# A change to a kernel

A Trainium2 kernel in raw Bass. Each change is traced through the code before it is run; then its result is given, and at the end why.

## The inputs

From the reference program:

~~~python
D_MODEL = 1024
BATCH = 1
SEQ = 128
DEPTH = 1
DEC_BATCH = 1
DEC_SEQ = 512
PAST_LEN = 256
GRID_W = 64
HEAD_DIM = 64
GROUP_W = D_MODEL // 4
D_MIX = 4 * GROUP_W
H_A = GROUP_W // HEAD_DIM
DK_A = HEAD_DIM
DV_A = HEAD_DIM
W_A = H_A * HEAD_DIM
H_B = GROUP_W // HEAD_DIM
DK_B = HEAD_DIM
DV_B = HEAD_DIM
W_B = H_B * HEAD_DIM
H_C = GROUP_W // HEAD_DIM
DK_C = HEAD_DIM
DV_C = HEAD_DIM
W_C = H_C * HEAD_DIM
W_D = GROUP_W
GDN_CONV = 5
HYENA_CONV = 3
HYENA_ORDER = 2
CHUNK = 64
HGRN_CHUNK = 16
POS_BANDS = 16
POS_DIM = 1 + 2 * POS_BANDS
FILTER_HIDDEN = 64
HYENA_TARGET = 1e-2
HYENA_FAST_DECAY = 0.3
HYENA_SLOW_DECAY = 1.5
N_EXPERTS = 64
TOP_K = 8
D_EXPERT = 128
D_SHARED = 128
ROUTED_SCALE = 2.5
EPS = 1e-6
IN_SIZES = (W_A, W_A, W_A, W_A, 2 * H_A, 2 * H_A,
            W_B, W_B, W_B, 2 * W_B,
            W_C, W_C, W_C, W_C, 2 * H_C, 2 * H_C,
            3 * W_D)
N_IN = 4 * W_A + 4 * H_A + 5 * W_B + 4 * W_C + 4 * H_C + 3 * W_D
~~~

The reference program's inputs, by name, type and shape:

~~~text
x_prompt: float32 [1, 128, 1024]
x_sample: float32 [1, 512, 1024]
c: float32 [1, 1024]
state_gdn: float32 [1, 1, 2, 4, 64, 64]
state_hgrn: float32 [1, 1, 2, 4, 64, 64]
state_mlstm_c: float32 [1, 1, 2, 4, 64, 64]
state_mlstm_n: float32 [1, 1, 2, 4, 64]
state_mlstm_m: float32 [1, 1, 2, 4]
c_ctx: float32 [1024]
norm1_g: float32 [1, 1024]
norm2_g: float32 [1, 1024]
w_mod: float32 [1, 1024, 6144]
b_mod: float32 [1, 6144]
w_in: float32 [1, 1024, 4128]
gdn_conv: float32 [1, 5, 768]
gdn_a_log: float32 [1, 2, 4]
gdn_dt_bias: float32 [1, 2, 4]
gdn_norm_g: float32 [1, 64]
hgrn_lb_logits: float32 [1, 2, 256]
hgrn_norm_g: float32 [1, 64]
mlstm_f_bias: float32 [1, 2, 4]
mlstm_norm_g: float32 [1, 64]
hyena_conv: float32 [1, 3, 768]
filt_w1: float32 [1, 33, 64]
filt_b1: float32 [1, 64]
filt_w2: float32 [1, 64, 64]
filt_b2: float32 [1, 64]
filt_w3: float32 [1, 64, 1024]
filt_freq: float32 [1, 64]
hyena_d: float32 [1, 2, 256]
w_out: float32 [1, 1024, 1024]
router_w: float32 [1, 1024, 64]
router_bias: float32 [1, 64]
exp_w_gate: float32 [1, 64, 1024, 128]
exp_w_up: float32 [1, 64, 1024, 128]
exp_w_down: float32 [1, 64, 128, 1024]
sh_w_gate: float32 [1, 1024, 128]
sh_w_up: float32 [1, 1024, 128]
sh_w_down: float32 [1, 128, 1024]
final_g: float32 [1024]
~~~

## The kernel

This version passes the check below. Parts that the changes do not touch are left out, as marked.

~~~python
import concourse.bass as bass
from concourse import mybir
from contextlib import ExitStack
import numpy as np
P = 128
D = 1024
KT = D // P
NT = 5
TOK = NT * P
SMP = 512
GW = 64
NE = 64
TOPK = 8
HD = 64
# ... lines 15 to 21 stand in the diff
BIG = 1e30
TINY = 2.0 ** -63
IN_OFF = dict(qa=0, ka=256, va=512, ga=768, ab=1024, qb=1040, ib=1296, gb=1552, fb=1808,
              qc=2320, kc=2576, vc=2832, oc=3088, fi=3344, ud=3360)
CONST = ["ident", "ones", "blk", "strict", "run", "big", "after"]
CONST_W = dict(ident=P, ones=P, blk=P, strict=2 * LV * P, run=2 * (LV + 1) * P, big=2 * P, after=2 * P)
def shape_constants():
    a = np.arange(P)
    row, col = a[:, None], a[None, :]
    strict, run = np.zeros((P, 2, LV, P)), np.zeros((P, 2, LV + 1, P))
    for l in range(LV):
# ... lines 33 to 36 left out
        mid = (col // (2 * s)) * 2 * s + s
        first = col < mid
# ... lines 39 to 42 left out
    after = np.stack([row > col, row < col], 1)
# ... lines 44 to 59 left out
    def split_dft(length):
        n, half = 2 * length, length // 2
        fwd, inv = [], []
        g = np.arange(half)[None, :]
        for odd in range(2):
            t = (2 * np.arange(half) + odd)[:, None]
            th, mid = 2 * np.pi * ((t * g) % n) / n, np.pi * (t % 4) / 2
# ... lines 67 to 71 left out
        def tiles(parts):
            both = np.stack([m for _, m in sorted(parts, key=lambda kv: kv[0])])
# ... lines 74 to 77 left out
    def positions(length):
# ... lines 79 to 83 left out
        feats = np.concatenate([tn[:, None], np.cos(ang), -np.sin(ang)], 1)
        deltas = np.abs(np.linspace(np.log(1e-2) / 1.5, np.log(1e-2) / 0.3, MW))
        dec = np.exp(-tn[:, None] * deltas[None, :])
        order = np.concatenate([np.arange(0, length, 2), np.arange(1, length, 2)]) if length == SMP else np.arange(length)
        return feats[order], dec[order]
    (fa, da), (fb, db) = positions(SMP), positions(P)
    feats = np.ascontiguousarray(np.concatenate([fa, fb], 0).T).astype(np.float32)
# ... lines 91 to 100 stand in the diff
    ALU = mybir.AluOpType
    ACT = mybir.ActivationFunctionType
    AX = mybir.AxisListType
    def spread(ap, axis, n):
        shape = list(ap.shape)
        shape.insert(axis, n)
        return ap.unsqueeze(axis).to_broadcast(shape)
    ctx = ExitStack()
    with ctx:
# ... lines 110 to 112 left out
        def sem(name):
            stage_sems.append(nc.alloc_semaphore(name=name))
            return stage_sems[-1]
# ... lines 116 to 119 left out
            def done(self, ins):
                self.n += 1
                ins.then_inc(self.sem, 1)
                self.eng.wait_ge(self.sem, self.n)
        PS = ctx.enter_context(nc.psum_tensor("PS", [P, 8, 512], F))
        cst = sb("cst", sum(CONST_W.values()))
        at, off = {}, 0
# ... lines 127 to 129 left out
        ident, ones, blk = at["ident"], at["ones"], at["blk"]
# ... lines 131 to 133 left out
        after = at["after"].rearrange("p (d n) -> p d n", d=2)
# ... lines 135 to 143 left out
        def part(start, words):
            return arena[:, start:start + words]
        x_at, y_at, r1_at, r2_at, r3_at = region(5120), region(5120), region(15360), region(19300), region(1536)
# ... lines 147 to 170 left out
        x_in = [sem(f"x_then_{n}_in") for n in ("rows", "prm", "lb")]
# ... lines 172 to 205 left out
        GROUPS = [("qa", 0, "f"), ("ka", 0, "f"), ("va", 0, "f"), ("ib", 0, "t"), ("fb", 0, "t"), ("fb", MW, "t"),
# ... lines 207 to 231 left out
        rows = part(r2_at + 16700, 768)
# ... lines 233 to 258 left out
        FIRST = []
        for _, t, _ in UNITS:
# ... lines 261 to 265 left out
        used = {k: 0 for k in pool_area}
        def scratch(where, words):
            a, n = pool_area[where]
            used[where] += words
            assert used[where] <= n, (where, used[where])
            return part(a + used[where] - words, words)
# ... lines 272 to 288 left out
        def halves_of(d, n):
            s, out = 1 << n, []
            for m in range(P // (2 * s)):
                first, second = slice(2 * s * m, 2 * s * m + s), slice(2 * s * m + s, 2 * s * (m + 1))
# ... lines 293 to 345 left out
         m_otaken, m_staken) = (sem("m_" + n) for n in
# ... lines 347 to 356 left out
        def halves(ap, l):
# ... lines 358 to 363 left out
        def key_query_parts(d, l):
            s, out = 64 >> l, []
            for m in range(P // (2 * s)):
                first, second = slice(2 * s * m, 2 * s * m + s), slice(2 * s * m + s, 2 * s * (m + 1))
# ... lines 368 to 404 left out
        with nc.Block() as block:
            @block.sync
            def _(sp):
# ... lines 408 to 424 left out
                def load_w_in(n):
                    name, extra, _ = GROUPS[n]
# ... lines 427 to 462 left out
                for n in range(3, len(GROUPS)):
                    free = outputs_before(n - 2)
# ... lines 465 to 1559 left out
            def _(act):
# ... lines 1561 to 1697 left out
                def inverse_out(i, n, x):
                    act.wait_ge(g_lv2, lev(i, n, x))
                    whole = heads(PS[:, bank_b(x), :])
# ... lines 1701 to 1706 left out
                def turned_out(i, n, x):
                    act.wait_ge(g_tr, rev(i, n, x))
                    turned = heads(PS[:, bank_a(x), :])
# ... lines 1710 to 1813 left out
            def _(pool):
# ... lines 1815 to 2012 left out
        (o_w, o_x, o_rw, o_rb, o_fg, o_scl, o_gd, o_gr, o_gt, o_ps, o_mul, o_x1, n2_sq, n2_mean, n2_root, n2_xn, n2_tr, n2_s,
         n2_p, r_ps, r_sig, r_g, b_ps, b_cp) = (sem("o_" + n) for n in
         "w x rw rb fg scl gd gr gt ps mul x1 sq mean root xn tr s p rps rsig rg bps bcp".split())
        mask = part(r1_at, NT * NE).rearrange("p (t n) -> p t n", t=NT)
        h2 = xn
# ... lines 2018 to 2027 stand in the diff
        eu = [w[:, 1024:2048].rearrange("p (k f) -> p k f", k=KT) for w in ew]
        ed = [w[:, 2048:3072] for w in ew]
        sact, sup, shid = (part(a, TOK) for a in (r2_at + 4096, r2_at + 4736, r2_at + 5376))
        keep = [r2_at + 17408]
        def kept(words):
# ... lines 2033 to 2041 stand in the diff
        token_col = [kept(1).bitcast(U32) for _ in range(2)]
        pair_col = [kept(1).bitcast(U32) for _ in range(2)]
# ... lines 2044 to 2050 stand in the diff
            assert taken[0] <= r1_at + 8192
            return part(taken[0] - words, words)
        off = scratch((NT + 1) * NE).rearrange("p (t n) -> p t n", t=NT + 1)
# ... lines 2054 to 2070 stand in the diff
        back = [part(r1_at + 1024 * i, 1024) for i in range(GB)]
        CHOICES = (0, 4, 1, 5, 2, 6, 3, 7)
        fjunk = part(r2_at + 12288, 1024)
        m_idx, m_cnt, m_off, m_hi, m_at, m_bl, m_tab, m_ecol, m_erow, m_exp, m_tok, m_beq = (
            sem("m_" + n) for n in "idx cnt off hi at bl tab ecol erow exp tok beq".split())
        f_own, g_pe, g_dve, g_sum, g_step = (sem("z_" + n) for n in "own pe dve sum step".split())
# ... lines 2077 to 2083 stand in the diff
        e_out = [sem(f"e_out{j}") for j in range(U)]
# ... lines 2085 to 2101 stand in the diff
            @block.sync
            def _(sp):
                sp.dma_start(part(r2_at + 8228, 512), T["dfts"][:, 4096:4608]).then_inc(f_dft, 16)
# ... lines 2105 to 2122 left out
                sp.dma_start(fin_row, T["final_g"].rearrange("(a n) -> a n", a=1).to_broadcast([P, D])).then_inc(o_fg, 16)
# ... lines 2124 to 2129 left out
                sp.dma_start(ed[1], T["sh_w_down"].rearrange("a f d -> f (a d)")).then_inc(s_w, 16)
                sp.dma_start(index, T["index"]).then_inc(m_idx, 16)
                h2_tokens = T["h2_rows"].rearrange("(t a) c -> t (a c)", a=4)
                def load_block(e, j):
# ... lines 2134 to 2165 stand in the diff
                        was_t, was_k = (n - GB) // TOPK, CHOICES[(n - GB) % TOPK]
                        if was_k == 0:
# ... lines 2168 to 2179 left out
            def _(pe):
# ... lines 2181 to 2387 left out
                def table(t):
                    if t == 0:
                        pe.wait_ge(m_off, NT + 1)
# ... lines 2391 to 2396 left out
                def shared_down(n):
# ... lines 2398 to 2400 left out
                    if n >= 4:
# ... lines 2402 to 2412 stand in the diff
                table(0)
# ... lines 2414 to 2423 left out
                row_transpose(8)
# ... lines 2425 to 2431 stand in the diff
                pe.wait_ge(m_slots, 2)
                for g in range(4):
                    mm = pe.matmul(PS[:, 7, COLS * g:COLS * g + COLS], spread_ident[g].rearrange("p a s -> p (a s)"), slots, start=True, stop=True)
                mm.then_inc(m_rows, 1)
                def transpose_x(b, j, fetched):
                    pe.wait_ge(e_x[j], fetched)
# ... lines 2438 to 2482 stand in the diff
                        pe.wait_ge(g_in[n % GB], 16 * (n // GB + 1))
                        if k == 4:
                            pe.wait_ge(g_diag, t + 1)
# ... lines 2486 to 2492 stand in the diff
                        mm.then_inc(g_pe, 1)
            @block.vector
            def _(dve):
                dve_order = Steps(dve, "dve_order2")
                MAGIC = 12582912.0
                for n, t in enumerate(TAP_ORDER):
# ... lines 2499 to 2512 left out
                def sums_differences(o, j):
                    dve.wait_ge(c_odd, 2 * o + j + 1)
                    first, second = prods[j][:, 0], prods[j][:, 1]
# ... lines 2516 to 2551 left out
                def products(o, j):
                    dve.wait_ge(c_sd, 2 * o + 2)
                    dve.wait_ge(f_h1, j + 1)
                    first, second = prods[j][:, 0], prods[j][:, 1]
# ... lines 2556 to 2588 left out
                def gated(o, s, pt):
                    col = 4 * s + 2 * o + pt
# ... lines 2591 to 2671 left out
                for g in range(4):
                    i = dve.tensor_copy(spread_ident[g], spread(ident[:, 32 * g:32 * g + 32], 1, 4))
                i.then_inc(m_slots, 1)
# ... lines 2675 to 2690 stand in the diff
                    dve_order.done(dve.tensor_tensor(b[:, NE:], a[:, NE:], a[:, NE - s:2 * NE - s], ALU.add))
                    a, b = b, a
                    s *= 2
# ... lines 2694 to 2708 stand in the diff
                dve_order.done(i)
# ... lines 2710 to 2712 left out
                dve_order.done(dve.tensor_scalar(hi, hi, MAGIC, None, ALU.add))
                dve.tensor_scalar(hi, hi, -MAGIC, None, ALU.add).then_inc(m_hi, 1)
# ... lines 2715 to 2717 left out
                for t in range(NT):
                    if t >= 2:
                        dve.wait_ge(m_tab, t - 1)
                    dve.tensor_tensor(at_block[t % 2][:, :, :], spread(iota[:, 0:COLS], 1, TOPK),
                                      spread(hi[:, t * TOPK:(t + 1) * TOPK], 2, COLS), ALU.is_equal).then_inc(m_beq, 1)
                    dve.tensor_tensor(at_slot[t % 2][:, :, :], spread(iota, 1, TOPK),
# ... lines 2724 to 2735 stand in the diff
                dve.tensor_scalar(token_row, halved, -MAGIC, None, ALU.add).then_inc(m_tok, 1)
                dve.tensor_scalar(slots, halved, -MAGIC, 4.0, ALU.add, ALU.mult).then_inc(m_slots, 1)
                dve.tensor_scalar(pair_row, PS[:, 6, 0:COLS], float(TOPK * TOK), None, ALU.add).then_inc(m_tok, 1)
                dve.wait_ge(m_rows, 1)
                dve.tensor_scalar(quarter_row, PS[:, 7, 0:4 * COLS].rearrange("p (g c) -> p c g", g=4), quarter_no, None,
                                  ALU.add).then_inc(m_quart, 1)
                def turn_x(b):
                    j = b % U
                    dve.wait_ge(e_x[j], fetched(b))
                    if b >= 2:
                        dve.wait_ge(e_gu, b - 1)
                    dve.transpose(xT[j % 2].rearrange("p k (g s) -> p g k s", s=32),
                                  xg[j].rearrange("p g (i k) -> p g k i", i=32)).then_inc(e_turn, 1)
                def hidden(b, j, first=False):
                    dve.wait_ge(e_silu, b + 1)
                    if not first:
                        dve.wait_ge(e_ps, b - 1)
                    dve.tensor_tensor(hid[j % 2], gact[j % 2], PS[:, j % 2, P:2 * P], ALU.mult).then_inc(e_hid, 1)
                def gates_of(t):
                    if t:
                        dve.wait_ge(g_of, t)
                    dve_order.done(dve.tensor_tensor(chosen, spread(D1[:, t, :], 1, TOPK), spread(d8[:, t, :], 2, NE), ALU.is_equal))
                    dve_order.done(dve.tensor_tensor(chosen, chosen, spread(gate[:, t, :], 1, TOPK), ALU.mult))
                    dve.tensor_reduce(gate_of[:, t, :], chosen, AX.X, ALU.add).then_inc(g_of, 1)
                def own(t):
# ... lines 2761 to 2783 stand in the diff
                    dve.wait_ge(f_sq2, t + 1)
                    dve.tensor_scalar(sumsq[:, t:t + 1], sumsq[:, t:t + 1], 1.0 / D, EPS, ALU.mult, ALU.add).then_inc(f_mn, 1)
# ... lines 2786 to 2819 left out
            def _(act):
# ... lines 2821 to 2928 left out
                def silu(b, j, first=False):
                    act.wait_ge(e_gu, b + 1)
                    if not first:
                        act.wait_ge(e_hid, b - 1)
                    act.activation(gact[j % 2], PS[:, j % 2, 0:P], ACT.Silu).then_inc(e_silu, 1)
                def take_y(b, j, free=None):
                    act.wait_ge(e_ps, b + 1)
                    if free is not None:
                        act.wait_ge(e_out[j], free)
                    act.activation(yb[j].rearrange("p (h n) -> p h n", h=2), PS[:, 4 + 2 * (j % 2):6 + 2 * (j % 2), :],
                                   ACT.Copy).then_inc(e_y, 1)
                act.wait_ge(s_hid, 1)
# ... lines 2941 to 2965 stand in the diff
                    i.then_inc(g_diag, 1)
# ... lines 2967 to 2984 left out
            def _(pool):
# ... lines 2986 to 3033 left out
                def gather_quarters(j, rows):
                    for g in range(4):
                        pool.indirect_dma_start(xg[j][:, g, :], None, T["h2_rows"], bass.IndirectOffsetOnAxis(rows[:, g:g + 1], 0),
                                                bounds_check=4 * TOK - 1, oob_is_err=False).then_inc(e_x[j], 16)
                def gather_rows(j, rows):
                    pool.indirect_dma_start(xg[j].rearrange("p g c -> p (g c)"), None, h2_tokens, bass.IndirectOffsetOnAxis(rows, 0),
                                            bounds_check=TOK - 1, oob_is_err=False).then_inc(e_x[j], 16)
                def scatter(j, rows):
                    pool.indirect_dma_start(T["y_rows"], bass.IndirectOffsetOnAxis(rows, 0), yb[j], None,
                                            bounds_check=TOPK * TOK - 1, oob_is_err=False).then_inc(e_out[j], 16)
                def fetch(b):
                    j = b % U
                    if b >= U:
                        if VECTOR[j]:
                            pool.wait_ge(e_turn, by_vector(b - U))
                        else:
                            pool.wait_ge(e_tr, by_tensor(b - U))
                    if b == VECTOR.index(True):
# ... lines 3052 to 3109 stand in the diff
       'hyena_conv', 'filt_w1', 'filt_b1', 'filt_w2', 'filt_b2', 'filt_w3', 'filt_freq', 'hyena_d',
       'w_out', 'router_w', 'router_bias', 'exp_w_gate', 'exp_w_up', 'exp_w_down', 'sh_w_gate',
       'sh_w_up', 'sh_w_down', 'final_g']
_OUT = [("y_prompt", (1, P, D)), ("y_sample", (1, SMP, D)), ("new_gdn", (1, 1, 2, 4, HD, HD)),
        ("new_hgrn", (1, 1, 2, 4, HD, HD)), ("new_c", (1, 1, 2, 4, HD, HD)), ("new_n", (1, 1, 2, 4, HD)),
        ("new_m", (1, 1, 2, 4))]
def kernel(**inputs):
# ... lines 3117 to 3130 left out
    T["index"] = nc.dram_tensor("const_index", index.shape, mybir.dt.float32, kind="ExternalInput").ap()
# ... lines 3132 to 3138 left out
~~~

## The check

Each version is built for the chip and then run in the instruction-level simulator with its race detector on. The run must end, and the outputs must be finite and agree with the reference within bounds. A version can fail by a data race, a semaphore race, a deadlock, NaN or inf, wrong values, a read of memory that it has not written, or a refusal by the build. The simulator fills memory that was never written with NaN and refuses most reads of bytes that still belong to an earlier tile.

## Change 1, to the kernel above

~~~diff
--- before.py
+++ after.py
@@ -15,7 +15,11 @@
 MW = 256
 LV = 7
 SPILL = TOK * TOPK // P
-COLS = NE + SPILL + 2
+WIDE, MIDDLE = 8, 48
+WHOLE = MIDDLE - 2
+SHARED = WIDE + (NE - MIDDLE - WIDE) // 2
+STATIC = WHOLE + SHARED
+COLS = STATIC + 2 + SPILL + NE - MIDDLE + 2
 PAIRS = NT * TOPK
 QROW = D // 4
 EPS = 1e-6
@@ -91,10 +95,26 @@
     decay = np.concatenate([da, db], 0).reshape(NT, P, MW).transpose(1, 0, 2)
     decay = np.ascontiguousarray(decay).reshape(P, -1).astype(np.float32)
     return masks, dfts, feats, decay
+def rank_places():
+    rows = np.zeros((P, 5))
+    for r in range(NE):
+        first = P if r < MIDDLE else P // 2
+        both = first + P // 2 if r < WIDE else first
+        if r < WHOLE:
+            place = P * r
+        elif r < MIDDLE:
+            place = P * (STATIC + r - WHOLE)
+        elif r >= NE - WIDE:
+            place = P * (WHOLE + r - (NE - WIDE)) + P // 2
+        else:
+            place = P * (WHOLE + WIDE) + P // 2 * (r - MIDDLE)
+        jump = P * (WHOLE + r) - first - place if r < WIDE else 0
+        rows[r] = place + 1, first, both, jump, P * (STATIC + 2) - both - place - jump
+    return rows
 def token_numbers():
     a = np.arange(P)
     pairs = TOPK * (a[:, None, None] + P * np.arange(NT)[None, :, None] - TOK) + np.arange(TOPK)
-    return np.concatenate([np.tile(a, (P, 1)), pairs.reshape(P, PAIRS), a[:, None], a[:, None] // 32], 1).astype(np.float32)
+    return np.concatenate([np.tile(a, (P, 1)), pairs.reshape(P, PAIRS), a[:, None], a[:, None] // 32, rank_places()], 1).astype(np.float32)
 def trunk_program(nc, T):
     F = mybir.dt.float32
     U32 = mybir.dt.uint32
@@ -2018,10 +2038,7 @@
         x_hat = part(r2_at + 6144, 5120).rearrange("p (t n) -> p t n", t=NT)
         LOGIT_BANK = (6, 7, 3, 2, 4)
         U = 4
-        LEAST = 3
-        FIXED = NE + 2
-        FULL = NE // U
-        MOST = SPILL // 2
+        MOST = (SPILL + NE - MIDDLE) // 2
         MAGIC = 12582912.0
         ew = [part(a, 3072) for a in (r2_at + 11264, r2_at + 14336, r1_at + 8192, r1_at + 11264)]
         eg = [w[:, 0:1024].rearrange("p (k f) -> p k f", k=KT) for w in ew]
@@ -2033,9 +2050,10 @@
             keep[0] += words
             assert keep[0] <= r2_at + 19300
             return part(keep[0] - words, words)
-        index = kept(P + PAIRS + 2)
+        index = kept(P + PAIRS + 7)
         iota, pair_less, slot_no = index[:, 0:P], index[:, P:P + PAIRS], index[:, P + PAIRS:P + PAIRS + 1]
         quarter_no = index[:, P + PAIRS + 1:P + PAIRS + 2]
+        places = index[:, P + PAIRS + 2:P + PAIRS + 7]
         token_row, pair_row = kept(COLS).bitcast(U32), kept(COLS).bitcast(U32)
         quarter_row = kept(4 * COLS).bitcast(U32).rearrange("p (c g) -> p c g", g=4)
         block_expert = kept(P + 1)[0:1].bitcast(U32)
@@ -2044,7 +2062,6 @@
         gate_of = kept(PAIRS).rearrange("p (t k) -> p t k", t=NT)
         D1 = kept(NT * NE).rearrange("p (t n) -> p t n", t=NT)
         d8 = kept(PAIRS).rearrange("p (t k) -> p t k", t=NT)
-        late, far, e_first = kept(NT * NE).rearrange("p (t n) -> p t n", t=NT), kept(NE), kept(NE)
         taken = [r1_at + NT * NE]
         def scratch(words):
             taken[0] += words
@@ -2054,17 +2071,23 @@
         cum = [scratch(2 * NE) for _ in range(2)]
         biased = scratch(NT * NE).rearrange("p (t n) -> p t n", t=NT)
         top8, gsum = scratch(PAIRS).rearrange("p (t k) -> p t k", t=NT), scratch(NT)
-        cmpb, ecol, ngf, erow = scratch(NE), scratch(1), scratch(1), scratch(P)
+        cmpb, ecol, ngf = scratch(NE), scratch(1), scratch(1)
         dest, hi, lo = scratch(PAIRS), scratch(PAIRS), scratch(PAIRS)
         at_slot = [scratch(TOPK * P).rearrange("p (k n) -> p k n", k=TOPK) for _ in range(2)]
         at_block = [scratch(TOPK * COLS).rearrange("p (k n) -> p k n", k=TOPK) for _ in range(2)]
         slots, halved = scratch(COLS), scratch(COLS)
+        late = [scratch(NT * NE).rearrange("p (t n) -> p t n", t=NT) for _ in range(2)]
+        far, falling, key, key_own, key_col, above, at_rank, expert_at, rank_col = (
+            scratch(n) for n in (NE, NE, NE, NE, 1, NE, NE, NE, 1))
+        placed, place_rows = (scratch(5 * NE).rearrange("p (i n) -> p i n", i=5) for _ in range(2))
+        FIRST1, FIRST, BOTH, JUMP, SPILL1 = (place_rows[:, i, :] for i in range(5))
         spread_ident = [scratch(P).rearrange("p (a s) -> p a s", a=4) for _ in range(4)]
         xg = [part(r1_at + D * i, D).rearrange("p (g c) -> p g c", g=4) for i in range(U)]
         xT = [part(r1_at + U * D + D * i, D).rearrange("p (k n) -> p k n", k=KT) for i in range(2)]
         yb = [part(y_at + 1024 * i, 1024) for i in range(U)]
         gact = [part(r2_at + 4096 + P * i, P) for i in range(2)]
         hid = [part(r2_at + 4352 + P * i, P) for i in range(2)]
+        mid = [part(y_at + 4096 + 8 * P, P), part(r2_at + 4608 + 12 * P, P)]
         chosen = part(r1_at + 6144, TOPK * NE).rearrange("p (k n) -> p k n", k=TOPK)
         weigh = [part(r2_at + 4608 + P * i, P) for i in range(12)] + [part(y_at + 4096 + P * i, P) for i in range(8)]
         GB = 14
@@ -2077,7 +2100,9 @@
         g_in = [sem(f"g_in{i}") for i in range(GB)]
         s_w, s_gu, s_up, s_act, s_hid, s_ps, s_acc = (sem("s_" + n) for n in "w gu up act hid ps acc".split())
         h2_out, x_col, y_col, m_slots, m_rows = sem("h2_out"), sem("x_col"), sem("y_col"), sem("m_slots"), sem("m_rows")
-        m_quart = sem("m_quart")
+        m_quart, m_key, m_rank, m_put, m_rcol, m_place, m_rrow, m_order = (
+            sem("m_" + n) for n in "quart key rank put rcol place rrow order".split())
+        e_mid, e_mT, e_free = sem("e_mid"), sem("e_mT"), sem("e_free")
         e_w, e_x = [sem(f"e_w{j}") for j in range(U)], [sem(f"e_x{j}") for j in range(U)]
         e_turn, e_tr, e_xT, e_gu, e_silu, e_hid, e_ps, e_y = (sem("e_" + n) for n in "turn tr xT gu silu hid ps y".split())
         g_of, g_diag, g_first = (sem("g_" + n) for n in "of diag first".split())
@@ -2085,17 +2110,36 @@
         f_x2, f_sq2, f_mn, f_rt, f_y, y_out = (sem("f2_" + n) for n in "x2 sq mn rt y out".split())
         def group_count(eng):
             eng.wait_ge(m_exp, 1)
-            return eng.value_load(block_expert[0:1, P:P + 1], min_val=0, max_val=MOST - LEAST) + LEAST
+            return eng.value_load(block_expert[0:1, P:P + 1], min_val=0, max_val=MOST) + 1
         VECTOR = tuple(j % 2 == 1 for j in range(U))
-        turns = [sum(VECTOR[c % U] for c in range(b + 1)) for b in range(FIXED)]
+        turns = [sum(VECTOR[c % U] for c in range(b + 1)) for b in range(STATIC)]
+        TURNS, COPIES = turns[-1], STATIC - turns[-1]
+        loads, blocks = [], []
+        def whole(r):
+            loads.append(r)
+            blocks.append((r, (len(loads) - 1,)))
+        for r in range(WIDE):
+            whole(r)
+            loads.append(NE - WIDE + r)
+            blocks.append((WHOLE + r, (len(loads) - 2, len(loads) - 1)))
+        for r in range(WIDE, WHOLE):
+            whole(r)
+            if r % 8 == 6 and r < 8 * (SHARED - WIDE) + WIDE:
+                n = r // 8 - 1
+                loads += [MIDDLE + 2 * n, MIDDLE + 2 * n + 1]
+                blocks.append((WHOLE + WIDE + n, (len(loads) - 2, len(loads) - 1)))
+        assert len(blocks) == STATIC and len(loads) == NE - 2 and sorted(c for c, _ in blocks) == list(range(STATIC))
+        last_use = {n: b for b, (_, used) in enumerate(blocks) for n in used}
+        halves = [sum(len(blocks[c][1]) > 1 for c in range(b + 1)) for b in range(STATIC)]
+        LIST = STATIC % U
+        assert len(loads) % U == LIST == 2
         def by_vector(b):
             return turns[b] if VECTOR[b % U] else None
         def by_tensor(b):
             return None if VECTOR[b % U] else b + 1 - turns[b]
         def fetched(b):
             return (64 if VECTOR[b % U] else 16) * (b // U + 1)
-        SPILL_T = FIXED - turns[-1] - 1
-        SPILL_X = [(64 if VECTOR[j] else 16) * (FULL + 1) for j in range(2)]
+        ROUNDS_X = [(64 if VECTOR[LIST + j] else 16) * (STATIC // U) for j in range(2)]
         def x_piece(j, k):
             return xg[j].rearrange("p g c -> p (g c)")[:, k:D:KT]
         with nc.Block() as block:
@@ -2134,32 +2178,31 @@
                     sp.dma_start(eg[j], wg[:, bass.ds(e, 1)].rearrange("p a k f -> p (a k) f")).then_inc(e_w[j], 16)
                     sp.dma_start(eu[j], wu[:, bass.ds(e, 1)].rearrange("p a k f -> p (a k) f")).then_inc(e_w[j], 16)
                     sp.dma_start(ed[j], wd[:, bass.ds(e, 1)].rearrange("p a d -> p (a d)")).then_inc(e_w[j], 16)
-                load_block(0, 0)
+                def load_rank(n):
+                    e = sp.value_load(block_expert[0:1, loads[n]:loads[n] + 1], min_val=0, max_val=NE - 1)
+                    if n >= U:
+                        sp.wait_ge(e_ps, last_use[n - U] + 1)
+                    load_block(e, n % U)
                 for t in range(NT):
                     sp.wait_ge(b_cp, 2 * t + 2)
                     sp.dma_start(h2_tokens[t * P:(t + 1) * P], h2[:, t, :]).then_inc(h2_out, 16)
+                sp.wait_ge(m_order, 1)
+                load_rank(0)
                 sp.wait_ge(s_ps, 2 * NT)
-                load_block(1, 1)
+                load_rank(1)
                 sp.wait_ge(h2_out, 16 * NT)
-                load_block(2, 2)
-                load_block(3, 3)
-                for b in range(U, NE):
-                    sp.wait_ge(e_ps, b - U + 1)
-                    load_block(b, b % U)
-                def spill_load(s, j, free):
-                    e = sp.value_load(block_expert[0:1, bass.ds(s, 1)], min_val=0, max_val=NE - 1)
-                    sp.wait_ge(e_ps, free)
-                    load_block(e, j)
+                for n in range(2, NE - 2):
+                    load_rank(n)
                 groups = group_count(sp)
-                for b in range(NE, FIXED):
-                    spill_load(b - NE, b % U, b - U + 1)
-                with sp.Fori(1, groups) as i:
+                with sp.Fori(0, groups) as i:
                     for j in range(2):
-                        spill_load(2 * i + j, j, 2 * i + (NE - 1 + j))
-                stored = 16 * groups + 16 * FULL
+                        e = sp.value_load(block_expert[0:1, bass.ds(2 * i + (NE + j), 1)], min_val=0, max_val=NE - 1)
+                        sp.wait_ge(e_free, 2 * i + (j + 1))
+                        load_block(e, LIST + j)
+                stored = 16 * groups + 16 * (STATIC // U)
                 sp.compute_val(stored)
                 for j in range(U):
-                    sp.wait_ge(e_out[j], stored if j < 2 else 16 * FULL)
+                    sp.wait_ge(e_out[j], stored)
                 for n in range(PAIRS):
                     t, k = n // TOPK, CHOICES[n % TOPK]
                     if n >= GB:
@@ -2402,11 +2445,21 @@
                         pe.wait_ge(s_acc, n - 3)
                     pe.matmul(PS[:, n % 4, :], shid[:, t * P:(t + 1) * P], ed[1][:, 512 * half:512 * half + 512],
                               start=True, stop=True).then_inc(s_ps, 1)
+                def ranks():
+                    pe.wait_ge(m_key, 1)
+                    pe.matmul(PS[:, 7, NT * NE:NT * NE + NE], ones, above, start=True, stop=True).then_inc(m_rank, 1)
+                def rows_by_expert():
+                    pe.wait_ge(m_put, 1)
+                    pe.matmul(PS[:, 7, 0:5 * NE], ones, placed.rearrange("p i n -> p (i n)"), start=True, stop=True).then_inc(m_place, 1)
+                    pe.wait_ge(m_rcol, 1)
+                    pe.matmul(PS[0:1, 7, 5 * NE:6 * NE], rank_col, ident[:, 0:NE], start=True, stop=True).then_inc(m_rrow, 1)
                 shared_in(eg[1], 0, 1)
                 count()
                 row_transpose(0)
                 row_transpose(1)
+                ranks()
                 shared_in(eu[1], 2, 0)
+                rows_by_expert()
                 row_transpose(2)
                 row_transpose(3)
                 shared_in(eu[1], 2, 1)
@@ -2425,7 +2478,7 @@
                 row_transpose(9)
                 table(3)
                 pe.wait_ge(m_ecol, 1)
-                pe.matmul(PS[0:1, 7, 0:P], ecol, ident, start=True, stop=True).then_inc(m_erow, 1)
+                pe.matmul(PS[0:1, 7, 6 * NE:6 * NE + P], ecol, ident, start=True, stop=True).then_inc(m_erow, 1)
                 table(4)
                 for n in range(4, 2 * NT):
                     shared_down(n)
@@ -2438,45 +2491,68 @@
                     for k in range(KT):
                         mm = pe.transpose(PS[:, 2 + k // 4, (k % 4) * P:(k % 4 + 1) * P], x_piece(j, k), ident)
                     mm.then_inc(e_tr, 1)
-                def gate_up(j, loaded, turned, copied):
-                    pe.wait_ge(e_w[j], 48 * loaded)
-                    if turned is not None:
-                        pe.wait_ge(e_turn, turned)
-                    else:
-                        pe.wait_ge(e_xT, copied)
+                def x_ready(b):
+                    if by_vector(b) is not None:
+                        pe.wait_ge(e_turn, by_vector(b))
+                    else:
+                        pe.wait_ge(e_xT, by_tensor(b))
+                def gate_up(p, j):
                     for w, col in ((eg[j], 0), (eu[j], P)):
                         for k in range(KT):
-                            mm = pe.matmul(PS[:, j % 2, col:col + P], w[:, k, :], xT[j % 2][:, k, :], start=k == 0, stop=k == KT - 1)
+                            mm = pe.matmul(PS[:, p, col:col + P], w[:, k, :], xT[p][:, k, :], start=k == 0, stop=k == KT - 1)
                     mm.then_inc(e_gu, 1)
-                def down(b, j, first=False):
+                def gate_up_halves(p, used):
+                    for k in range(KT):
+                        for n, j in enumerate(used):
+                            r = slice(HD * n, HD * n + HD)
+                            both = ew[j][:, 0:2 * D].rearrange("p (w k f) -> p k w f", w=2, k=KT)[:, k]
+                            mm = pe.matmul(PS[r, p, 0:2 * P].rearrange("p (w f) -> p w f", w=2), xT[p][:, k, r], both,
+                                           start=k == 0, stop=k == KT - 1)
+                    mm.then_inc(e_gu, 1)
+                def turn_halves(b):
+                    pe.wait_ge(e_mid, halves[b])
+                    pe.transpose(PS[:, b % 2, 2 * P:3 * P], mid[b % 2], ident).then_inc(e_mT, 1)
+                def down(b, p, used, first=False, freed=False):
                     pe.wait_ge(e_hid, b + 1)
                     if not first:
                         pe.wait_ge(e_y, b - 1)
                     for half in range(2):
-                        mm = pe.matmul(PS[:, 4 + 2 * (j % 2) + half, :], hid[j % 2], ed[j][:, 512 * half:512 * half + 512],
-                                       start=True, stop=True)
+                        for n, j in enumerate(used):
+                            r = slice(HD * n, HD * n + HD) if len(used) > 1 else slice(0, P)
+                            mm = pe.matmul(PS[r, 4 + 2 * p + half, :], hid[p][:, r], ed[j][:, 512 * half:512 * half + 512],
+                                           start=True, stop=True)
+                            if freed and half == 0 and n == 0:
+                                mm.then_inc(e_free, 1)
                     mm.then_inc(e_ps, 1)
                 pe.wait_ge(s_acc, 2 * NT)
                 pe.wait_ge(s_up, 1)
-                if by_tensor(0) is not None:
-                    transpose_x(0, 0, fetched(0))
-                for b in range(FIXED):
-                    gate_up(b % U, b // U + 1, by_vector(b), by_tensor(b))
-                    if b + 1 < FIXED and by_vector(b + 1) is None:
+                frees = sorted(last_use[len(loads) - U + LIST + j - 2] + 1 for j in range(2))
+                transpose_x(0, 0, fetched(0))
+                for b, (_, used) in enumerate(blocks):
+                    for n in used:
+                        pe.wait_ge(e_w[n % U], 48 * (n // U + 1))
+                    x_ready(b)
+                    if len(used) > 1:
+                        gate_up_halves(b % 2, [n % U for n in used])
+                    else:
+                        gate_up(b % 2, used[0] % U)
+                    if b + 1 < STATIC and by_vector(b + 1) is None:
                         transpose_x(b + 1, (b + 1) % U, fetched(b + 1))
                     if b:
-                        down(b - 1, (b - 1) % U, b <= 2)
-                def spill(i, before):
-                    transpose_x(None, 0, 16 * i + SPILL_X[0])
-                    down(2 * i + (NE - 1), before)
-                    gate_up(0, i + (FULL + 1), None, 2 * i + SPILL_T)
-                    transpose_x(None, 1, 16 * i + SPILL_X[1])
-                    down(2 * i + NE, 0)
-                    gate_up(1, i + (FULL + 1), None, 2 * i + (SPILL_T + 1))
+                        down(b - 1, (b - 1) % 2, [n % U for n in blocks[b - 1][1]], b <= 2, b - 1 in frees)
+                    if len(used) > 1:
+                        turn_halves(b)
+                down(STATIC - 1, (STATIC - 1) % 2, [n % U for n in blocks[-1][1]], False, STATIC - 1 in frees)
                 groups = group_count(pe)
-                with pe.Fori(1, groups) as i:
-                    spill(i, 1)
-                down(2 * groups + (NE - 1), 1)
+                with pe.Fori(0, groups) as i:
+                    for j in range(2):
+                        transpose_x(None, LIST + j, 16 * i + (ROUNDS_X[j] + 16))
+                        if j:
+                            down(2 * i + STATIC, 0, [LIST], False, True)
+                        pe.wait_ge(e_w[LIST + j], 48 * i + 48 * (len(loads) // U + 1))
+                        pe.wait_ge(e_xT, 2 * i + (COPIES + j + 1))
+                        gate_up(j, LIST + j)
+                    down(2 * i + (STATIC + 1), 1, [LIST + 1], False, True)
                 for t in range(NT):
                     for k in range(4, TOPK):
                         n = TOPK * t + CHOICES.index(k)
@@ -2486,7 +2562,7 @@
                         if t >= 2 and k == 4:
                             pe.wait_ge(g_sum, t - 1)
                         if t < 2 and k == 4:
-                            pe.wait_ge(e_y, 2 * groups + NE)
+                            pe.wait_ge(e_y, 2 * groups + STATIC)
                         for half in range(2):
                             mm = pe.matmul(PS[:, 4 + 2 * (t % 2) + half, :], weigh[4 * t + k - 4], back[n % GB][:, 512 * half:512 * half + 512],
                                            start=k == 4, stop=k == TOPK - 1)
@@ -2675,16 +2751,33 @@
                 dve_order.done(dve.memset(off[:, 0, :], 0.0))
                 for c in cum:
                     dve_order.done(dve.memset(c[:, 0:NE], 0.0))
+                dve_order.done(dve.tensor_scalar(falling, iota[:, 0:NE], -1.0, float(NE - 1), ALU.mult, ALU.add))
                 dve.wait_ge(m_cnt, 1)
                 for t in range(NT):
                     dve.tensor_tensor(off[:, t + 1, :], off[:, t, :], PS[:, 7, t * NE:(t + 1) * NE], ALU.add).then_inc(m_off, 1)
                     dve.wait_ge(m_off, t + 1)
+                dve_order.done(dve.scalar_tensor_tensor(out=key, in0=off[:, NT, :], scalar=float(NE), in1=falling, op0=ALU.mult, op1=ALU.add))
+                dve_order.done(dve.tensor_tensor(key_own, key, ident[:, 0:NE], ALU.mult))
+                dve_order.done(dve.tensor_reduce(key_col, key_own, AX.X, ALU.add))
+                dve.tensor_scalar(above, key, key_col, None, ALU.is_lt).then_inc(m_key, 1)
+                dve_order.done(dve.tensor_tensor(D1[:, :, :], off[:, 0:NT, :],
+                                                 PS[:, 6, 0:NT * NE].rearrange("p (t n) -> p t n", t=NT), ALU.add))
+                dve.wait_ge(m_rank, 1)
+                dve_order.done(dve.tensor_scalar(at_rank, PS[:, 7, NT * NE:NT * NE + NE], slot_no, None, ALU.is_equal))
+                dve.tensor_tensor(placed, spread(at_rank, 1, 5), spread(places, 2, NE), ALU.mult).then_inc(m_put, 1)
+                dve_order.done(dve.tensor_tensor(expert_at, at_rank, iota[:, 0:NE], ALU.mult))
+                dve.tensor_reduce(rank_col, expert_at, AX.X, ALU.add).then_inc(m_rcol, 1)
+                dve.wait_ge(m_place, 1)
+                dve_order.done(dve.tensor_copy(place_rows.rearrange("p i n -> p (i n)"), PS[:, 7, 0:5 * NE]))
                 a, b = cum
                 c = a[:, NE:]
-                dve_order.done(dve.tensor_scalar(c, off[:, NT, :], 1.0 / P, (P - 1) / P - (P - 1) / (2 * P), ALU.mult, ALU.add))
+                dve_order.done(dve.tensor_tensor(c, off[:, NT, :], BOTH, ALU.subtract))
+                dve.wait_ge(m_rrow, 1)
+                dve.tensor_copy(block_expert[0:1, 0:NE], PS[0:1, 7, 5 * NE:6 * NE])
+                dve.tensor_copy(block_expert[0:1, NE:NE + 2], PS[0:1, 7, 5 * NE + WHOLE:5 * NE + MIDDLE]).then_inc(m_order, 1)
+                dve_order.done(dve.tensor_scalar(c, c, 1.0 / P, (P - 1) / (2 * P), ALU.mult, ALU.add))
                 dve_order.done(dve.tensor_scalar(c, c, MAGIC, None, ALU.add))
-                dve_order.done(dve.tensor_scalar(c, c, -MAGIC, -1.0, ALU.add, ALU.add))
-                dve.tensor_scalar(c, c, 0.0, None, ALU.max).then_inc(m_off, 1)
+                dve.tensor_scalar(c, c, -MAGIC, 0.0, ALU.add, ALU.max).then_inc(m_off, 1)
                 dve.wait_ge(m_off, NT + 1)
                 s = 1
                 while s < NE:
@@ -2694,15 +2787,14 @@
                 incl, excl = a[:, NE:], a[:, NE - 1:2 * NE - 1]
                 dve_order.done(dve.tensor_scalar(cmpb, incl, slot_no, None, ALU.is_le))
                 dve.tensor_reduce(ecol, cmpb, AX.X, ALU.add).then_inc(m_ecol, 1)
-                dve.tensor_scalar(e_first, iota[:, 0:NE], float(P), 1.0, ALU.mult, ALU.add)
-                dve.tensor_scalar(far, excl, float(P), float((NE - 1) * P + 1), ALU.mult, ALU.add)
-                dve_order.done(dve.tensor_tensor(D1[:, :, :], off[:, 0:NT, :],
-                                                 PS[:, 6, 0:NT * NE].rearrange("p (t n) -> p t n", t=NT), ALU.add))
-                dve.tensor_scalar(late, D1, float(P), None, ALU.is_ge)
-                dve_order.done(dve.tensor_tensor(far, far, e_first, ALU.subtract))
-                dve.tensor_tensor(late, late, spread(far, 1, NT), ALU.mult)
-                dve_order.done(dve.tensor_tensor(D1, D1, spread(e_first, 1, NT), ALU.add))
-                dve_order.done(dve.tensor_tensor(D1, D1, late, ALU.add))
+                dve_order.done(dve.scalar_tensor_tensor(out=far, in0=excl, scalar=float(P), in1=SPILL1, op0=ALU.mult, op1=ALU.add))
+                dve.tensor_tensor(late[0], D1, spread(FIRST, 1, NT), ALU.is_ge)
+                dve_order.done(dve.tensor_tensor(late[1], D1, spread(BOTH, 1, NT), ALU.is_ge))
+                dve.tensor_tensor(late[0], late[0], spread(JUMP, 1, NT), ALU.mult)
+                dve.tensor_tensor(late[1], late[1], spread(far, 1, NT), ALU.mult)
+                dve_order.done(dve.tensor_tensor(D1, D1, spread(FIRST1, 1, NT), ALU.add))
+                dve_order.done(dve.tensor_tensor(D1, D1, late[0], ALU.add))
+                dve_order.done(dve.tensor_tensor(D1, D1, late[1], ALU.add))
                 dve_order.done(dve.tensor_tensor(D1, D1, mask, ALU.mult))
                 for t in range(NT):
                     i = dve.max(d8[:, t, :], D1[:, t, :])
@@ -2724,12 +2816,10 @@
                                       spread(lo[:, t * TOPK:(t + 1) * TOPK], 2, P), ALU.is_equal).then_inc(m_at, 1)
                 dve_order.done(dve.tensor_scalar(ngf, incl[:, NE - 1:NE], 0.5, 0.25, ALU.mult, ALU.add))
                 dve_order.done(dve.tensor_scalar(ngf, ngf, MAGIC, None, ALU.add))
-                dve_order.done(dve.tensor_scalar(ngf, ngf, -MAGIC, -float(LEAST), ALU.add, ALU.add))
-                dve_order.done(dve.tensor_scalar(ngf, ngf, 0.0, None, ALU.max))
+                dve_order.done(dve.tensor_scalar(ngf, ngf, -MAGIC, None, ALU.add))
                 dve_order.done(dve.tensor_copy(block_expert[0:1, P:P + 1], ngf[0:1, :]))
                 dve.wait_ge(m_erow, 1)
-                dve_order.done(dve.tensor_scalar(erow[0:1, :], PS[0:1, 7, 0:P], float(NE - 1), None, ALU.min))
-                dve.tensor_copy(block_expert[0:1, 0:P], erow[0:1, :]).then_inc(m_exp, 1)
+                dve.tensor_scalar(block_expert[0:1, NE + 2:P], PS[0:1, 7, 6 * NE:6 * NE + NE - 2], float(NE - 1), None, ALU.min).then_inc(m_exp, 1)
                 dve.wait_ge(m_tab, NT)
                 dve_order.done(dve.tensor_scalar(halved, PS[:, 6, 0:COLS], TOPK * TOK - (TOPK - 1) / 2, 1.0 / TOPK, ALU.add, ALU.mult))
                 dve_order.done(dve.tensor_scalar(halved, halved, MAGIC, None, ALU.add))
@@ -2761,23 +2851,34 @@
                     dve.wait_ge(s_acc, 2 * t + 2)
                     dve_order.done(dve.tensor_tensor(acc[:, t, :], acc[:, t, :], gate_row[:, 1, t // 4, :], ALU.mult))
                     dve.tensor_tensor(xt[:, t, :], xt[:, t, :], acc[:, t, :], ALU.add).then_inc(f_own, 1)
-                for b in range(2):
-                    if by_vector(b) is not None:
-                        turn_x(b)
-                for b in range(FIXED):
-                    hidden(b, b % U, b < 2)
-                    if b + 2 < FIXED and by_vector(b + 2) is not None:
+                def middle(b):
+                    dve.wait_ge(e_silu, b + 1)
+                    if halves[b] > 2:
+                        dve.wait_ge(e_mT, halves[b] - 2)
+                    dve.tensor_tensor(mid[b % 2], gact[b % 2], PS[:, b % 2, P:2 * P], ALU.mult).then_inc(e_mid, 1)
+                def turned_middle(b):
+                    dve.wait_ge(e_mT, halves[b])
+                    if b >= 2:
+                        dve.wait_ge(e_ps, b - 1)
+                    dve.tensor_copy(hid[b % 2], PS[:, b % 2, 2 * P:3 * P]).then_inc(e_hid, 1)
+                turn_x(1)
+                for b, (_, used) in enumerate(blocks):
+                    if len(used) > 1:
+                        middle(b)
+                    else:
+                        hidden(b, b % U, b < 2)
+                    if b + 2 < STATIC and by_vector(b + 2) is not None:
                         turn_x(b + 2)
+                    if len(used) > 1:
+                        turned_middle(b)
                     if b < NT:
                         own(b)
                     elif b < 2 * NT:
                         gates_of(b - NT)
-                def spill(i):
-                    hidden(2 * i + NE, 0)
-                    hidden(2 * i + (NE + 1), 1)
                 groups = group_count(dve)
-                with dve.Fori(1, groups) as i:
-                    spill(i)
+                with dve.Fori(0, groups) as i:
+                    hidden(2 * i + STATIC, 0)
+                    hidden(2 * i + (STATIC + 1), 1)
                 dve.wait_ge(f_own, NT)
                 dve.wait_ge(o_fg, 16)
                 def last_mean(t):
@@ -2941,25 +3042,22 @@
                 def copy_xT(j, transposed):
                     act.wait_ge(e_tr, transposed)
                     act.activation(xT[j % 2].rearrange("p (h k) n -> p h (k n)", h=2), PS[:, 2:4, :], ACT.Copy).then_inc(e_xT, 1)
-                if by_tensor(0) is not None:
-                    copy_xT(0, 1)
-                for b in range(FIXED):
+                copy_xT(0, 1)
+                for b in range(STATIC):
                     silu(b, b % U, b < 2)
-                    if b + 1 < FIXED and by_tensor(b + 1) is not None:
+                    if b + 1 < STATIC and by_tensor(b + 1) is not None:
                         copy_xT((b + 1) % U, by_tensor(b + 1))
                     if b:
                         take_y(b - 1, (b - 1) % U, 16 * ((b - 1) // U) if b > U else None)
-                def spill(i, before, free):
-                    copy_xT(0, 2 * i + SPILL_T)
-                    take_y(2 * i + (NE - 1), before, free)
-                    silu(2 * i + NE, 0)
-                    copy_xT(1, 2 * i + (SPILL_T + 1))
-                    take_y(2 * i + NE, 0, 16 * i + 16 * FULL)
-                    silu(2 * i + (NE + 1), 1)
+                take_y(STATIC - 1, (STATIC - 1) % U, 16 * ((STATIC - 1) // U))
                 groups = group_count(act)
-                with act.Fori(1, groups) as i:
-                    spill(i, 1, 16 * i + 16 * (FULL - 1))
-                take_y(2 * groups + (NE - 1), 1, 16 * groups + 16 * (FULL - 1))
+                with act.Fori(0, groups) as i:
+                    for j in range(2):
+                        copy_xT(j, 2 * i + (COPIES + j + 1))
+                        if j:
+                            take_y(2 * i + STATIC, LIST, 16 * i + 16 * (STATIC // U))
+                        silu(2 * i + (STATIC + j), j)
+                    take_y(2 * i + (STATIC + 1), LIST + 1, 16 * i + 16 * (STATIC // U))
                 def weigh_out(t):
                     for k in range(4, TOPK):
                         i = act.activation(weigh[4 * t + k - 4], ident, ACT.Copy, scale=gate_of[:, t, k:k + 1])
@@ -3052,58 +3150,52 @@
                         pool.wait_ge(m_quart, 1)
                     elif b == VECTOR.index(False):
                         pool.wait_ge(m_tok, 1)
+                    col = blocks[b][0]
                     if VECTOR[j]:
-                        gather_quarters(j, quarter_row[:, b, :])
-                    else:
-                        gather_rows(j, token_row[:, b:b + 1])
+                        gather_quarters(j, quarter_row[:, col, :])
+                    else:
+                        gather_rows(j, token_row[:, col:col + 1])
                 def store(b):
                     if b == 0:
                         pool.wait_ge(m_tok, 2)
                     pool.wait_ge(e_y, b + 1)
-                    scatter(b % U, pair_row[:, b:b + 1])
+                    scatter(b % U, pair_row[:, blocks[b][0]:blocks[b][0] + 1])
                 LAG = 5
-                for b in range(FIXED):
+                for b in range(STATIC):
                     fetch(b)
                     if b >= LAG:
                         store(b - LAG)
-                def fetch_spill(i, j, free, transposed):
-                    block, copied = 2 * i + (NE + j), 2 * i + (j - 1)
-                    pool.compute_val(block)
-                    pool.compute_val(copied)
-                    pool.wait_ge(free, transposed)
-                    pool.tensor_copy(token_col[j], token_row[:, bass.ds(block, 1)]).then_inc(x_col, 1)
-                    pool.wait_ge(h2_out, 16 * NT)
-                    pool.wait_ge(x_col, copied)
-                    gather_rows(j, token_col[j])
-                def store_spill(i, j):
-                    block, evicted = 2 * i + (NE + j), 2 * i + (NE + j + 1)
-                    copied, stored = 2 * i + (j - 1), 16 * i + 16 * FULL
-                    pool.compute_val(block)
-                    pool.compute_val(evicted)
-                    pool.compute_val(stored)
-                    pool.compute_val(copied)
-                    pool.wait_ge(e_out[j], stored)
-                    pool.tensor_copy(pair_col[j], pair_row[:, bass.ds(block, 1)]).then_inc(y_col, 1)
-                    pool.wait_ge(h2_out, 16 * NT)
-                    pool.wait_ge(y_col, copied)
-                    pool.wait_ge(h2_out, 16 * NT)
-                    pool.wait_ge(e_y, evicted)
-                    scatter(j, pair_col[j])
+                for b in range(STATIC - LAG, STATIC - 2):
+                    store(b)
                 groups = group_count(pool)
-                for j in range(2):
-                    store(FIXED - LAG + j)
-                    if VECTOR[j]:
-                        fetch_spill(1, j, e_turn, by_vector(NE + j))
-                    else:
-                        fetch_spill(1, j, e_tr, by_tensor(NE + j))
-                for b in range(FIXED - LAG + 2, FIXED):
-                    store(b)
-                with pool.Fori(2, groups) as i:
+                pool.wait_ge(e_turn, TURNS)
+                with pool.Fori(0, groups) as i:
                     for j in range(2):
-                        fetch_spill(i, j, e_tr, 2 * i + (SPILL_T - 2 + j))
-                        store_spill(i - 1, j)
-                for j in range(2):
-                    store_spill(groups - 1, j)
+                        block, copied, free = 2 * i + (STATIC + j), 2 * i + (j + 1), 2 * i + COPIES
+                        pool.compute_val(block)
+                        pool.compute_val(copied)
+                        pool.compute_val(free)
+                        pool.wait_ge(e_tr, free)
+                        pool.tensor_copy(token_col[j], token_row[:, bass.ds(block, 1)]).then_inc(x_col, 1)
+                        pool.wait_ge(h2_out, 16 * NT)
+                        pool.wait_ge(x_col, copied)
+                        gather_rows(LIST + j, token_col[j])
+                    for b in range(STATIC - 2, STATIC):
+                        store(b)
+                    for j in range(2):
+                        block, copied, kept_free = 2 * i + (STATIC + j), 2 * i + (j + 1), 16 * i + 16 * (STATIC // U)
+                        evicted = block + 1
+                        pool.compute_val(block)
+                        pool.compute_val(copied)
+                        pool.compute_val(kept_free)
+                        pool.compute_val(evicted)
+                        pool.wait_ge(e_out[LIST + j], kept_free)
+                        pool.tensor_copy(pair_col[j], pair_row[:, bass.ds(block, 1)]).then_inc(y_col, 1)
+                        pool.wait_ge(h2_out, 16 * NT)
+                        pool.wait_ge(y_col, copied)
+                        pool.wait_ge(h2_out, 16 * NT)
+                        pool.wait_ge(e_y, evicted)
+                        scatter(LIST + j, pair_col[j])
 _IN = ['x_prompt', 'x_sample', 'c', 'state_gdn', 'state_hgrn', 'state_mlstm_c', 'state_mlstm_n',
        'state_mlstm_m', 'c_ctx', 'norm1_g', 'norm2_g', 'w_mod', 'b_mod', 'w_in', 'gdn_conv', 'gdn_a_log',
        'gdn_dt_bias', 'gdn_norm_g', 'hgrn_lb_logits', 'hgrn_norm_g', 'mlstm_f_bias', 'mlstm_norm_g',
~~~

### Trace

1. The hunks, in order.
- Constants: `WIDE=8`, `MIDDLE=48`, so `WHOLE=46`, `SHARED=8+(64-48-8)//2=12`, `STATIC=58`, `COLS=58+2+40+16+2=118`.
- `rank_places` and `token_numbers`: five more index columns (`index` is 128+40+7 wide).
- `MOST=28`; `LEAST`, `FIXED` and `FULL` go.
- Buffers: `places`, two `late`, ranking scratch, `placed`, `place_rows`, `mid[0]` at `y_at + 4096 + 8 * P`, `mid[1]` at `r2_at + 6144`.
- New semaphores `m_key … m_order`, `e_mid`, `e_mT`, `e_free`.
- Host plan: `loads`, `blocks`, `halves`, `last_use`, `LIST=2`.
- SP: loads take their experts by rank, in the order of `loads`; the loop waits on `e_free`.
- PE: `ranks`, `rows_by_expert` (bank 7), the `m_erow` matmul moves to columns 384:512, half-block matmuls, `turn_halves` into columns 256:384 of bank 0/1, a rolled loop.
- DVE: ranking chain, `place_rows`, `D1` with two jumps, `middle`, `turned_middle`, loop.
- ACT: loop over slots 2 and 3. Pool: loop with gathers, repeated stores of 56 and 57, scatters.

2. Scratch space. The start is 320; then off 384, cum 256, biased 320, top8/gsum 45, cmpb/ecol/ngf 66, dest/hi/lo 120, at_slot 2048, at_block 2*8*118=1888, slots/halved 236, late 640, ranking vectors 7*64+2=450, placed and place_rows 640, spread_ident 512. The total is 7925, within 8192. Bank 7 ends at 384+128=512 columns, exactly full. Both fit.

3. The plan. Ranks 0..7 give blocks 0..15: even whole, odd shared. Rank 8 is block 16; rank 14 is block 22, then shared 23; later shared blocks are 32, 41 and 50; rank 45 is block 57. Blocks number 58 and loads 16+38+8=62, which the asserts agree with.

4. Does the ranking chain order its PSUM accesses? DVE reads counts in bank 7 until `m_off` reaches 5, then issues `m_key`. PE `ranks()` waits `m_key` and writes columns 320:384. DVE reads them after `m_rank`, computes `placed` (`m_put`), then `rank_col` (`m_rcol`), and only then does `dve.wait_ge(m_place, 1)`.
PE: `pe.wait_ge(m_put, 1)`, matmul into `PS[:, 7, 0:5 * NE]` incrementing `m_place`, `pe.wait_ge(m_rcol, 1)`, matmul into `PS[0:1, 7, 5 * NE:6 * NE]` incrementing `m_rrow`.

5. After `m_place` becomes 1, DVE runs `tensor_copy(place_rows…, PS[:, 7, 0:5 * NE])`, a read of bank 7 on all quadrants. `m_rcol` was raised by DVE before that copy, so nothing makes the PE's second matmul wait for the copy. `dve.wait_ge(m_rrow, 1)` comes after the copy and after the subtract, too late to order it. The write is to bank 7, quadrant 0, the copy reads bank 7, quadrant 0. The columns are disjoint, but the Trainium skill's PSUM page says that TensorE writing and VectorE reading one bank and quadrant collide even at disjoint columns. This pair is unordered in both directions on every input.

6. Does `mid[0]` lie in free bytes? `y_at` is `region(5120)`, and 4096+8*128=5120, so `mid[0]` starts exactly past that region. `weigh` already takes `y_at+4096..5120`. The body of `region` is left out; if it packs in order, the next words are `r1_at`, which is `xg[0][:, 0, 0:128]`. Even shared blocks are 32 and 50. At `middle(50)` block 52's gather into `xg[0]` needs the transpose of block 48 but nothing of block 50, and its reader, `transpose_x(52, 0, …)`, runs in step 51. Nothing orders that gather against the DVE write, and block 52's rows would be damaged. This is probable, resting on the unseen packing.

7. Half-block PSUM: group n=0 writes partitions 0:64, n=1 writes 64:128, so their `start` flags clear different quadrants. `turn_halves(b)` waits `e_mid`, after both readers of bank b%2. `turned_middle(b)` reads columns 256:384; `gate_up` of b+2 follows `down(b)`, which waits `e_hid` b+1. Closed. `middle(3)` rewrites `mid[1]` without an `e_mT` wait, but DVE's `turned_middle(1)` already waited `e_mT` 1. Closed.

8. Is `e_free` early? It is raised on the half 0 matmul. Loads 58 and 59 (slots 2, 3) last serve blocks 54 and 55; `frees` is [55, 56], one block later, so for trip 0 the older reads are complete, since matmuls complete in order. For trip 1 with j=0, SP waits `e_free` 3, raised by half 0 of `down(58, 0, [LIST])`. Half 1 of that same down still reads `ed[2][:, 512:1024]`, while `load_block(e, 2)` writes `ed[2]`. No wait orders them: another data race, if the routing gives groups of at least 2.

9. Pool loop counts. Slots 0 and 1 get 14 static stores plus one per trip of blocks 56/57; slots 2 and 3 get 14 plus one per trip. `stored = 16*groups+16*14` matches all four. `groups` is at least 1, so blocks 56 and 57 are always stored. The repeats write identical rows of `y_rows` without waiting between trips, another unordered pair when groups exceeds 1. `token_col` is reused after `e_tr` 2i+COPIES, covering both previous gathers' readers. No deadlock appears: trip 0's PE waits need `e_x` from Pool gathers, which wait only for static transposes.

10. Group count: n spill blocks give round(0.5n+0.25), hence ceil(n/2), plus 1; spill table entries start at `NE+2`. Consistent.

11. Ranking of findings. The bank 7 overlap of DVE's `place_rows` copy with the PE's `rank_col` matmul comes first, before any expert block, and depends on neither routing nor unseen code. Next is `mid[0]` over `xg[0]`, then `e_free` at half 0. All three are unordered accesses, the first to one bank and quadrant, the other two to the same bytes. The forecast is a data race, a PSUM bank conflict first.

Verdict before the run: it fails with a data race (chance of passing: 12 in 100).

### Result

The version failed with a data race.

~~~text
PsumBankConflict: PSUM bank conflict (core 0): DVE READ(PS) and the earlier PE WRITE(PS) both use PSUM bank 7, partitions 0-31, and nothing orders them: the earlier instruction is PE instruction #2661 and engine DVE is only synchronized with PE instructions through #2660.
Prior Instruction I-7939 :  PE Matmult wait:S[m_rcol]>=1 out=[dt.float32@PS_set+3904:[[4096, 1], [1, 64]]] in=[dt.float32@cst_set:[[4736, 128], [1, 64]], dt.float32@arena_set+17012:[[48464, 128], [1, 1]]] start_tensor_calc=True stop_tensor_calc=True tile_size=(128, 32) tile_position=(0, 0)  update:S[m_rrow]++1
Current Instruction I-10131 : DVE TensorCopy wait:S[m_place]>=1 out=[dt.float32@arena_set+17333:[[48464, 128], [1, 320]]] in=[dt.float32@PS_set+3584:[[4096, 128], [1, 320]]]  update:S[dve_order2]++1
Prior Instruction Traceback:
  File 
~~~

## Trying a fix

Step 5 found it: PE #2661, the `m_rcol` matmul raising `m_rrow`, against DVE I-10131, the `place_rows` copy released by `m_place`, in bank 7. The `m_rrow` wait must precede the copy. Also mended: steps 6 (r1_at = 17012 - 6772 = 10240), 8 and 9.

~~~diff
--- before.py
+++ after.py
@@ -2088,5 +2088,5 @@
         gact = [part(r2_at + 4096 + P * i, P) for i in range(2)]
         hid = [part(r2_at + 4352 + P * i, P) for i in range(2)]
-        mid = [part(y_at + 4096 + 8 * P, P), part(r2_at + 4608 + 12 * P, P)]
+        mid = [part(r2_at + 4608 + 13 * P, P), part(r2_at + 4608 + 12 * P, P)]
         chosen = part(r1_at + 6144, TOPK * NE).rearrange("p (k n) -> p k n", k=TOPK)
         weigh = [part(r2_at + 4608 + P * i, P) for i in range(12)] + [part(y_at + 4096 + P * i, P) for i in range(8)]
@@ -2198,5 +2198,5 @@
                     for j in range(2):
                         e = sp.value_load(block_expert[0:1, bass.ds(2 * i + (NE + j), 1)], min_val=0, max_val=NE - 1)
-                        sp.wait_ge(e_free, 2 * i + (j + 1))
+                        sp.wait_ge(e_ps, 2 * i + (STATIC - 1 + j))
                         load_block(e, LIST + j)
                 stored = 16 * groups + 16 * (STATIC // U)
@@ -2769,9 +2769,9 @@
                 dve.tensor_reduce(rank_col, expert_at, AX.X, ALU.add).then_inc(m_rcol, 1)
                 dve.wait_ge(m_place, 1)
+                dve.wait_ge(m_rrow, 1)
                 dve_order.done(dve.tensor_copy(place_rows.rearrange("p i n -> p (i n)"), PS[:, 7, 0:5 * NE]))
                 a, b = cum
                 c = a[:, NE:]
                 dve_order.done(dve.tensor_tensor(c, off[:, NT, :], BOTH, ALU.subtract))
-                dve.wait_ge(m_rrow, 1)
                 dve.tensor_copy(block_expert[0:1, 0:NE], PS[0:1, 7, 5 * NE:6 * NE])
                 dve.tensor_copy(block_expert[0:1, NE:NE + 2], PS[0:1, 7, 5 * NE + WHOLE:5 * NE + MIDDLE]).then_inc(m_order, 1)
@@ -3182,4 +3182,7 @@
                         gather_rows(LIST + j, token_col[j])
                     for b in range(STATIC - 2, STATIC):
+                        again = 16 * i + 16 * (STATIC // U)
+                        pool.compute_val(again)
+                        pool.wait_ge(e_out[b % U], again)
                         store(b)
                     for j in range(2):
~~~

Both PE writes now finish before the copy, and PE needs only `m_put` and `m_rcol`, raised earlier, so no cycle arises. `mid[0]` joins `mid[1]` in the old `x_hat` bytes, likely dead by then. The `e_ps` counts 57+j+2i name downs issued before the loads are needed; `e_out` starts at 224. Remaining risk: left-out row transposes and users of `x_hat`, or register waits in the Pool loop. Chance of passing: 72 in 100.

The patched version failed with a data race.

~~~text
RaceCondition: Single-core race (core 0)
WRITE(arena) without proper synchronization with prior op READ(arena) which is DVE instruction #1006, but this WRITE is only synchronized with DVE instructions through #1005.
Prior Instruction I-10232 : DVE TensorTensor wait:S[dve_order2]>=60 out=[dt.float32@arena_set:[[48464, 128], [1, 1024]]] in=[dt.float32@arena_set:[[48464, 128], [1, 1024]], dt.float32@arena_set+31744:[[48464, 128], [1, 1024]]] op=AluOpType.add  update:S[z_own]++1
Current Instruction I-10234 : DVE TensorTensor wait:S[e_silu]>=2 out=[dt.float32@arena_set+31744:[[48464, 128], [1, 128]]] in=[dt.float32@arena_set+29824:[[48464, 128], [1, 128]], dt.float32@PS_set+640:[[4096, 128], [1, 128]]] op=AluOpType.mult  update:S[e_mid]++1
~~~

### A second try, on top of the first

The first fault is gone; another that it hid shows in its place. The prior op, DVE #1006, is the add of `own(0)`: it reads `acc[:, 0, :]` at arena 31744 and raises `z_own`, which is `f_own`. The current op is the multiply of `middle(1)`, writing `mid[1]` to 31744:31872. Buffer offsets give r2_at = 29824 - 4096 - 128 = 25600, so `mid[1]` = 25600 + 6144 = 31744, the head of that tile. Block 0 runs `own(0)`, then block 1 runs `middle(1)`, which waits only `e_silu`; nothing confirms that the add has finished reading. The change's choice of bytes set it off. A wait for `f_own` 1 inside `middle` supplies the order. It serves `mid[0]`, in the same tile, as well. The multiply of `own(0)` already rewrote the whole tile, so no older user remains.

~~~diff
--- before.py
+++ after.py
@@ -2853,4 +2853,5 @@
                     dve.tensor_tensor(xt[:, t, :], xt[:, t, :], acc[:, t, :], ALU.add).then_inc(f_own, 1)
                 def middle(b):
+                    dve.wait_ge(f_own, 1)
                     dve.wait_ge(e_silu, b + 1)
                     if halves[b] > 2:
~~~

`own(0)` is issued at b = 0, before DVE reaches `middle(1)`, and raises `f_own` to 1 when its add completes, so the wait ends and closes the write after read. Later `own` calls touch other tiles of `acc`. `e_mT` orders the reuse of both buffers. Remaining risk: later faults that this one hid, chiefly in the half blocks, the rolled loops and the Pool register waits, none of which the detector had reached. Chance of passing: 73 in 100.

The patched version passed the check.

The pass confirms that the patched version meets the check; it was not run on a chip. The last patch cures the reported order and gives up nothing of the change; the wait could also stand only before `middle(1)`. The first try's `mid[0]`, `e_ps` and `e_out` hunks were not tested alone. Calling the bytes of `mid[1]` "likely dead by then" guessed at left-out lines; `own(0)` was reading them. The second try says that the detector had reached none of the half blocks, but the multiply it reported belongs to one, block 1. The first try says that the `m_rrow` wait must precede the copy; raising `m_rcol` after the copy would also have ordered the pair. Trip 0's `e_ps` counts, 57 and 58, exceed the 55 and 56 needed. That hunk also gives up the change's release of a weight slot by `e_free`, which is still raised but which no printed line waits for.

## Why change 1 failed

The deciding rule is in the message: two engines used one PSUM bank and quadrant and nothing orders them; the Trainium skill's PSUM page says that two engines there at the same time collide even at disjoint columns. By that page a chip could be harmed where the two overlap in time, with `PSUM_COLLISION` and mostly wrong data for the reader; not run on a chip. Before the change, neither the row matmul nor the copy existed.

The second rule is the checker's: on VectorE, as here, a later write needs a wait or an explicit drain that confirms the earlier read. Queue order alone did not satisfy it. No run here shows that a chip would go wrong at this pair, whose two instructions stand in one in-order queue. Before the change there was no `mid` to write over those bytes.

The trace in hindsight. Step 5 decided it, and named the exact pair.

One slip: step 9 says the Pool gathers "wait only for static transposes". They also wait for `h2_out` at 80 and for `x_col`, and Pool first waits for `m_exp` and, in `store(55)`, for `e_y` at 56.

Step 6 rested on the unseen `region`; the arena offset in the first message bears its packing out. The patched version moves `mid[0]` off `xg[0]`.

The trace missed that `mid[1]` lay on bytes which `own(0)` reads. Step 7 closed only the reuse of `mid[1]` between half blocks.

The patched version orders the slot loads of step 8 by `e_ps` and the repeated stores of step 9 by `e_out`. The races on later trips need `groups` of at least 2; whether the test reaches that is not shown.

To carry over. When a change packs several small matmul results into one PSUM bank, check for each matmul that every access by another engine to that bank and quadrant, at any columns, is ordered against it: either the access is finished before a semaphore that the matmul waits on is raised, or the access waits for the matmul, as in the patch. When it places a new buffer over old bytes, check that their last reader is confirmed done by a wait or a drain (a barrier's included), even where that reader runs on the same engine.
